# A change to a kernel

A Trainium2 kernel in Tile. Each change is traced through the code before it is run; then its result is given, and at the end why.

## The inputs

From the reference program:

~~~python
D_MODEL = 1024
BATCH = 1
SEQ = 512
DEPTH = 2
N_A_LAYERS = DEPTH // 2
N_B_LAYERS = DEPTH - N_A_LAYERS
CONV_WIDTH = 31
HEAD_DIM = 64
N_HEADS = D_MODEL // HEAD_DIM
N_KV_HEADS = N_HEADS // 4
GROUP = N_HEADS // N_KV_HEADS
WINDOW = 128
BLOCK = 128
N_BUCKETS = 32
MAX_DISTANCE = 128
D_FF = -(-8 * D_MODEL // (3 * 256)) * 256
EPS = 1e-6
NEG_INF = -1e30
kernel_name = "yoco_conformer_swa_sink_hybrid"
_drawn_inputs = setup_inputs
def setup_inputs(seed: int = 0) -> dict:
    key = jax.random.key(seed)
    ks = jax.random.split(key, 24)
    f32 = jnp.float32
    D, HD, KVD = D_MODEL, N_HEADS * HEAD_DIM, N_KV_HEADS * HEAD_DIM
    nrm = lambda k, shape, scale: jax.random.normal(k, shape, f32) * scale
    gain = lambda k, shape: 1.0 + 0.05 * jax.random.normal(k, shape, f32)
    return {
        "x": jax.random.normal(ks[0], (BATCH, SEQ, D), f32),
        "norm_mix": gain(ks[1], (DEPTH, D)),
        "norm_ffn": gain(ks[2], (DEPTH, D)),
        "conv_w_pw1": nrm(ks[3], (N_A_LAYERS, D, 2 * D), D ** -0.5),
        "conv_b_pw1": nrm(ks[4], (N_A_LAYERS, 2 * D), 0.02),
        "conv_w_dw": nrm(ks[5], (N_A_LAYERS, CONV_WIDTH, D), CONV_WIDTH ** -0.5),
        "conv_b_dw": nrm(ks[6], (N_A_LAYERS, D), 0.02),
        "conv_ln_g": gain(ks[7], (N_A_LAYERS, D)),
        "conv_ln_b": nrm(ks[8], (N_A_LAYERS, D), 0.02),
        "conv_w_pw2": nrm(ks[9], (N_A_LAYERS, D, D), D ** -0.5),
        "conv_b_pw2": nrm(ks[10], (N_A_LAYERS, D), 0.02),
        "norm_kv": gain(ks[11], (D,)),
        "w_kv": nrm(ks[12], (D, 2 * KVD), D ** -0.5),
        "w_q": nrm(ks[13], (N_B_LAYERS, D, HD), D ** -0.5),
        "w_o": nrm(ks[14], (N_B_LAYERS, HD, D), HD ** -0.5),
        "sinks": nrm(ks[15], (N_B_LAYERS, N_HEADS), 0.5),
        "rel_bias": nrm(ks[16], (N_BUCKETS, N_HEADS), 0.5),
        "ffn_w_up": nrm(ks[17], (DEPTH, D, 2 * D_FF), D ** -0.5),
        "ffn_w_down": nrm(ks[18], (DEPTH, D_FF, D), D_FF ** -0.5),
        "norm_final": gain(ks[19], (D,)),
    }
def setup_inputs(seed=0):
    import zlib
    import numpy as np
    out = dict(_drawn_inputs(seed))
    spreads = {}
    factors = {'conv_b_pw1': 3.659, 'conv_ln_b': 4.162, 'norm_kv': 4.739, 'sinks': 8.0}
    for name, (base, spread) in spreads.items():
        noise = np.random.default_rng([zlib.crc32(name.encode()), seed]).standard_normal(out[name].shape)
        drawn = base * np.exp(spread * noise) if base else spread * noise
        out[name] = __import__('jax').numpy.asarray(drawn.astype(out[name].dtype))
    for name, factor in factors.items():
        out[name] = (out[name] * factor).astype(out[name].dtype)
    return out
~~~

## The kernel

This version passes the check below. Parts that the changes do not touch are left out, as marked.

~~~python
from contextlib import ExitStack, nullcontext
import numpy as np
import concourse.bass as bass
import concourse.tile as tile
from concourse import mybir
from concourse.masks import make_identity
from concourse._compat import with_exitstack
F32 = mybir.dt.float32
F32R = mybir.dt.float32r
AF = mybir.ActivationFunctionType
ALU = mybir.AluOpType
PSUM = bass.MemoryType.PSUM
DRAM = bass.MemoryType.DRAM
P = 128
D = 1024
S = 512
FF = 2816
KT = D // P
FT = FF // P
TAPS = 31
PAD = TAPS - 1
NH = 16
HD = 64
NBLK = S // P
BAND = 2 * P
NBUCKET = 32
EPS = 1e-6
# ... lines 28 to 38 stand in the diff
_c = 0
for _n, _k in (("mix0", 8), ("mix1", 8), ("ffn0", 8), ("ffn1", 8), ("b1", 16), ("bdw", 8),
               ("lng", 8), ("lnb", 8), ("b2", 8), ("kv", 8), ("fin", 8)):
    PARAM_COLS[_n] = _c
    _c += _k
NPARAM = _c
def chunk_plan():
    plan = []
    def pw2():
        for g in range(2):
            for kp in range(KT // 2):
                plan.append(("pw2", kp, g))
    def ffn(layer, lo, hi):
        for pair in range(lo, hi):
            for half in range(2):
                for which in range(2):
                    plan.append(("up", layer, pair, half, which))
# ... lines 56 to 64 stand in the diff
    ffn(0, *HALVES0[1])
    for part in range(2):
        for half in range(2):
            plan.append(("kv", part, half))
    for g in range(2):
        for kp in range(KT // 2):
            plan.append(("q", kp, g))
    for part in range(2):
        for g in range(2):
            for kp in range(2):
                plan.append(("o", part * 2 + kp, g))
    ffn(1, *HALVES1[0])
# ... lines 77 to 83 stand in the diff
    q = w["w_q"][0][:, HEAD_COLS]
    o = w["w_o"][0][HEAD_COLS, :]
    for i, c in enumerate(CHUNKS):
        if c[0] == "pw1":
            t = w["conv_w_pw1"][0][:, c[1] * P:(c[1] + 1) * P].reshape(KT, P, P)
        elif c[0] in ("kv", "up"):
            if c[0] == "kv":
                src, half, col = w["w_kv"], c[2], c[1] * 256
            else:
                src, half, col = w["ffn_w_up"][c[1]], c[3], c[4] * FF + c[2] * 256
            t = src[half * 512:(half + 1) * 512, col:col + 256].reshape(4, P, 256)
        else:
            src = {"pw2": w["conv_w_pw2"][0], "q": q, "o": o}.get(c[0])
            if src is None:
                src = w["ffn_w_down"][c[1]]
            kp, g = c[-2], c[-1]
            t = src[kp * 256:(kp + 1) * 256, g * 512:(g + 1) * 512].reshape(2, P, 512)
        out[i].reshape(P, t.shape[0], t.shape[2])[...] = t.transpose(1, 0, 2)
    return out
def lay_params(w):
    vecs = {
        "mix0": w["norm_mix"][0], "mix1": w["norm_mix"][1],
        "ffn0": w["norm_ffn"][0], "ffn1": w["norm_ffn"][1],
        "b1": w["conv_b_pw1"][0], "bdw": w["conv_b_dw"][0],
        "lng": w["conv_ln_g"][0], "lnb": w["conv_ln_b"][0],
        "b2": w["conv_b_pw2"][0], "kv": w["norm_kv"], "fin": w["norm_final"],
    }
    return np.concatenate([vecs[n].reshape(-1, P) for n in PARAM_COLS]).T.copy()
def band_onehot():
    dist = np.arange(128)
    half = NBUCKET // 2
    ratio = np.log(np.maximum(dist, 1).astype(np.float32) / half) / np.float32(np.log(128 / half))
    large = np.minimum(half + (ratio * (NBUCKET - half)).astype(np.int32), NBUCKET - 1)
    bucket = np.where(dist < half, dist, large)
# ... lines 118 to 124 left out
def hybrid_trunk(ctx: ExitStack, tc: tile.TileContext, xT, W, prm_in, wdw_in, sinks, relb, onehot, outT):
    nc = tc.nc
    cpool = ctx.enter_context(tc.tile_pool(name="const", bufs=1))
    quads = ctx.enter_context(tc.tile_pool(name="quads", bufs=11))
    wpool = ctx.enter_context(tc.tile_pool(name="wts", bufs=3))
    tmp = ctx.enter_context(tc.tile_pool(name="tmp", bufs=5))
    small = ctx.enter_context(tc.tile_pool(name="small", bufs=4))
    ps = ctx.enter_context(tc.tile_pool(name="ps", bufs=8, space=PSUM))
    dpool = ctx.enter_context(tc.tile_pool(name="dram", bufs=1, space=DRAM))
    ctr = [0]
    def uid(s):
        ctr[0] += 1
        return f"{s}{ctr[0]}"
    def bank():
        return ps.tile([P, 512], F32, tag="bank", name=uid("bank"))
    def quad(dt=F32R):
        return quads.tile([P, 4, 512], dt, tag="quad", name=uid("quad"))
    def temp():
        return tmp.tile([P, 512], F32, tag="tmp", name=uid("tmp"))
    def f32(ap):
        return ap.bitcast(F32)
    stream = {"dma": 0, "split": 0, "use": 0}
    raws, splits = {}, {}
    DMA_AHEAD, SPLIT_AHEAD = 6, 2
    lo_engine = [nc.vector]
    def load(upto):
        while stream["dma"] < min(len(PLAN), upto):
            i = stream["dma"]
            r = wpool.tile([P, 1024], F32, tag="raw", name=uid("raw"), bufs=4)
            nc.sync.dma_start(r, W[CHUNK_AT[PLAN[i]]])
            raws[i] = r
            stream["dma"] += 1
    def advance():
        u = stream["use"]
        load(u + DMA_AHEAD)
        while stream["split"] < min(len(PLAN), u + SPLIT_AHEAD):
# ... lines 161 to 167 stand in the diff
            lo = wpool.tile([P, 1024], F32R, tag="wlo", name=uid("wlo"))
# ... lines 169 to 176 stand in the diff
                background.pop(0)
# ... lines 178 to 187 stand in the diff
        i = stream["use"]
# ... lines 189 to 198 stand in the diff
    class Act:
        def __init__(self, n, w=512):
            self.per = 2048 // w
            self.q = [tuple(quads.tile([P, self.per, w], F32R, tag="quad", name=uid("quad")) for _ in range(2))
                      for _ in range(-(-n // self.per))]
# ... lines 204 to 220 stand in the diff
    nc.gpsimd.memset(ones_c, 1.0)
    ones_m = cpool.tile([P, P], F32, tag="ones_m", name="ones_m")
    nc.gpsimd.memset(ones_m, 1.0)
    mean_m = cpool.tile([P, P], F32, tag="mean_m", name="mean_m")
    nc.gpsimd.memset(mean_m, 1.0 / D)
    mhalf = cpool.tile([P, 4], F32, tag="mhalf", name="mhalf")
    nc.gpsimd.memset(mhalf, -0.5)
    def col(name, i):
        c = PARAM_COLS[name] + i
# ... lines 230 to 246 stand in the diff
                self.eng.tensor_add(sq, self.acc, sq)
                self.acc = sq
        def step1(self):
            if self.stage:
# ... lines 251 to 259 stand in the diff
            nc.gpsimd.tensor_tensor(self.rs[:, 0:n], ms[:, 0:n], mhalf[:, 0:n], op=ALU.pow)
            self.diag = temp()[:, 0:self.w]
            nc.vector.tensor_mul(self.diag.rearrange("p (n q) -> p n q", n=n),
                                 ident.unsqueeze(1).to_broadcast([P, n, P]),
                                 self.rs[:, 0:n].unsqueeze(2).to_broadcast([P, n, P]))
        def step2(self):
            self.step1()
# ... lines 267 to 276 stand in the diff
        nc.scalar.mul(dst[0], src, g)
        nc.vector.scalar_tensor_tensor(dst[1], src, g, f32(dst[0]), op0=ALU.mult, op1=ALU.subtract)
    def split(dst, src):
        nc.scalar.copy(dst[0], src)
# ... lines 281 to 288 stand in the diff
            if ci == nk - 1:
# ... lines 290 to 297 stand in the diff
                on_step()
                on_step()
    def ffn_part(layer, part, xg, tok, rms, on_h=None):
        lo, hi = (HALVES0, HALVES1)[layer][part]
# ... lines 302 to 308 stand in the diff
                    order = [(k, m) for k in range(4) for m in range(2)]
                    if half == 1:
                        order = [(k, m) for m in range(2) for k in range(4)]
# ... lines 312 to 318 stand in the diff
            for m in range(2):
                t1, t2 = temp()[:, 0:w], temp()[:, 0:w]
                nc.vector.tensor_mul(t1, banks[m], rs_bc)
                nc.scalar.activation(t1, t1, AF.Silu)
                nc.vector.tensor_mul(t2, banks[2 + m], rs_bc)
# ... lines 324 to 330 stand in the diff
                t = h[g * 4 + m][:, tok]
                nc.vector.tensor_add(t, banks[m], t)
                if on_h is not None:
                    on_h(g * 4 + m)
    class Next:
        def __init__(self, gains, x=None, bc=None, tok=ALL):
            self.gains, self.tok = gains, tok
            self.x, self.rms = x, None
            self.bc = bc
        def on_h(self, i):
            if self.x is None:
                self.x = {self.gains[0]: Act(KT)}
            if self.rms is None:
                self.bc = new_bc() if self.bc is None else self.bc
                self.rms = Rms(self.bc, self.tok)
            g = self.gains[0]
            split_scaled(cut(self.x[g][i], self.tok), h[i][:, self.tok], col(g, i))
            self.rms.add(h[i][:, self.tok])
        def later(self):
            for g in self.gains[1:]:
                self.x[g] = Act(KT)
# ... lines 352 to 598 stand in the diff
        pw2(h0.z, n0)
        ffn_part(0, 0, x0["ffn0"], HALF[0], n0.rms)
        flush()
        n1 = Next(("ffn0",), x0, bc0, HALF[1])
        pw2(h1.z, n1)
        ffn_part(0, 0, x0["ffn0"], HALF[1], n1.rms)
    class Both:
        def step1(self):
            pass
        def step2(self):
            return bc0
    nxt = Next(("kv", "mix1"))
    with tc.tile_pool(name="attn", bufs=2) as at:
        bias = at.tile([P, NH, BAND], F32, tag="bias", name="bias", bufs=1)
        lhs = at.tile([NBUCKET + 1, NH], F32, tag="lhs", name="lhs", bufs=1)
        oh = at.tile([NBUCKET + 1, 3 * P], F32, tag="oh", name="oh", bufs=1)
        sk = at.tile([P, NH], F32, tag="sk", name="sk", bufs=1)
        nc.sync.dma_start(sk, sinks.to_broadcast([P, NH]))
        nc.sync.dma_start(lhs[0:NBUCKET, :], relb)
        nc.sync.dma_start(oh, onehot)
        nc.vector.memset(lhs[NBUCKET:NBUCKET + 1, :], NEG)
        pf = bank()
        nc.tensor.matmul(pf[0:NH, 0:3 * P], lhs, oh, start=True, stop=True)
        fs = at.tile([NH, 3 * P], F32, tag="fs", name="fs", bufs=1)
        nc.vector.tensor_copy(fs, pf[0:NH, 0:3 * P])
        fd = dpool.tile([P, NH, 3 * P], F32, tag="fd", name="fd")
        nc.sync.dma_start(fd.rearrange("q h k -> h q k"), fs.unsqueeze(1).to_broadcast([NH, P, 3 * P]))
        nc.sync.dma_start(bias, bass.AP(tensor=fd.tensor, offset=fd.offset + 127,
                                        ap=[[NH * 3 * P - 1, P], [3 * P, NH], [1, BAND]]))
        ffn_part(0, 1, x0["ffn0"], ALL, Both(), nxt.on_h)
        x, rms = nxt.x, nxt.rms
        background.append(nxt.later())
        rate[0] = 2
        xkv = x["kv"]
        kq = quads.tile([P, 2, 2, 512], F32R, tag="quad", name="kq")
        vq = quads.tile([P, 2, 4, 256], F32R, tag="quad", name="vq")
        kb = [bank() for _ in range(2)]
        for half in range(2):
            whi, wlo = get("kv", 0, half)
            for k in range(4):
                for m in range(2):
                    sl = slice(m * P, (m + 1) * P)
                    mm3(kb[m], (whi[:, k, sl], wlo[:, k, sl]), xkv[half * 4 + k],
                        half == 0 and k == 0, half == 1 and k == 3)
        rms.step1()
        vb = [bank() for _ in range(4)]
        for half in range(2):
            whi, wlo = get("kv", 1, half)
            for k in range(4):
                xh, xl = xkv[half * 4 + k]
                for n in range(4):
                    ts = slice(n * P, (n + 1) * P)
                    mm3(vb[n][:, 0:256], (xh[:, ts], xl[:, ts]), (whi[:, k, :], wlo[:, k, :]),
                        half == 0 and k == 0, half == 1 and k == 3)
            if half == 0:
                rs_bc = rms.step2()
                rs = rms.rs
                for m in range(2):
                    t = temp()
                    nc.vector.tensor_mul(t, kb[m], rs_bc)
                    split((kq[:, 0, m, :], kq[:, 1, m, :]), t)
        flush()
        rate[0] = 0
        for n in range(4):
            t = temp()
            nc.vector.tensor_scalar(t[:, 0:256], vb[n][:, 0:256], rs[:, n:n + 1], None, op0=ALU.mult)
            split((vq[:, 0, n, :], vq[:, 1, n, :]), t[:, 0:256])
        qs = [None, None]
        os_ = [None, None]
        def q_evac(g, banks):
            qs[g] = (quad(), quad())
            for m in range(4):
                t = temp()
                nc.vector.scalar_tensor_tensor(t, banks[m], HD ** -0.5, rs_bc, op0=ALU.mult, op1=ALU.mult)
                split((qs[g][0][:, m, :], qs[g][1][:, m, :]), t)
        def unit(gp, g, n):
            off = HD * g
            rows = slice(off, off + HD)
            qt = slice(n * P, (n + 1) * P)
            k0 = max(n - 1, 0) * P
            nk = 1 if n == 0 else 2
            w = nk * P
            head0 = gp * 8 + g * 4
            sc = at.tile([P, 4, BAND], F32, tag="sc", name=uid("sc"))
            m4 = small.tile([P, 4], F32, tag="m4", name=uid("m4"))
            for hp in range(2):
                pb = bank().rearrange("p (a b) -> p a b", a=2)
                for e in range(2):
# ... lines 687 to 689 left out
                    mm3(pb[:, e, :], (qh, ql), (kh, kl), True, True)
                for e in range(2):
                    j = hp * 2 + e
                    nc.vector.tensor_tensor_reduce(
                        sc[:, j, 0:w], pb[:, e, 0:w], bias[:, head0 + j, BAND - w:BAND],
                        op0=ALU.add, op1=ALU.max, scale=1.0, scalar=sk[:, head0 + j:head0 + j + 1],
                        accum_out=m4[:, j:j + 1])
            yield
            nm = small.tile([P, 4], F32, tag="nm", name=uid("nm"))
            nc.vector.tensor_scalar(nm, m4, -1.0, None, op0=ALU.mult)
            es = small.tile([P, 4], F32, tag="es", name=uid("es"))
            nc.vector.tensor_sub(es, sk[:, head0:head0 + 4], m4)
            nc.scalar.activation(es, es, AF.Exp)
            sm = small.tile([P, 4], F32, tag="sm", name=uid("sm"))
            for j in range(4):
                nc.scalar.activation(sc[:, j, 0:w], sc[:, j, 0:w], AF.Exp, bias=nm[:, j:j + 1],
# ... lines 706 to 708 left out
            for j in range(4):
                nc.gpsimd.tensor_scalar(sc[:, j, 0:w], sc[:, j, 0:w], sm[:, j:j + 1], 0.0,
                                        op0=ALU.mult, op1=ALU.add)
            yield
            pts = []
            for kb_ in range(nk):
                pt = bank()
                for j in range(4):
                    nc.tensor.transpose(pt[:, j * P:(j + 1) * P], sc[:, j, kb_ * P:(kb_ + 1) * P], ident)
                hi = at.tile([P, 512], F32R, tag="pth", name=uid("pth"), bufs=2)
                lo = at.tile([P, 512], F32R, tag="ptl", name=uid("ptl"), bufs=2)
                nc.scalar.copy(hi, pt)
                nc.vector.tensor_sub(lo, pt, f32(hi))
                pts.append((hi, lo))
            yield
            po = bank()
            for kb_ in range(nk):
                blk = k0 // P + kb_
                vs = slice(gp * P, (gp + 1) * P)
                mm3(po, (vq[:, 0, blk, vs], vq[:, 1, blk, vs]), pts[kb_], kb_ == 0, kb_ == nk - 1)
            src = po[rows, :].rearrange("p (j q) -> p j q", j=4)
            if os_[gp] is None:
                os_[gp] = (quad(), quad())
            nc.scalar.copy(os_[gp][0][rows, :, qt], src)
            nc.vector.tensor_sub(os_[gp][1][rows, :, qt], src, f32(os_[gp][0][rows, :, qt]))
            yield
        def pipeline(gp):
            units = [unit(gp, g, n) for n in range(NBLK) for g in range(2)]
            done = 0
            for t in range(len(units) + 3):
                for d in (3, 2, 1, 0):
                    if 0 <= t - d < len(units):
                        next(units[t - d])
                yield
        def drain(it):
            for _ in it:
                pass
        xq = x["mix1"]
        banks = [bank() for _ in range(4)]
        down_group([(("q", kp, 0), 2 * kp) for kp in range(4)], lambda kt: xq[kt], banks)
        q_evac(0, banks)
        p0 = pipeline(0)
        banks = [bank() for _ in range(4)]
        down_group([(("q", kp, 1), 2 * kp) for kp in range(4)], lambda kt: xq[kt], banks,
                   on_step=lambda: next(p0, None))
        q_evac(1, banks)
# ... lines 755 to 757 left out
        for part in range(2):
            for g in range(2):
                banks = [bank() for _ in range(4)]
                down_group([(("o", part * 2 + kp, g), 2 * kp) for kp in range(2)],
                           lambda kt: (os_[part][0][:, kt, :], os_[part][1][:, kt, :]), banks,
                           on_step=(lambda: next(p1, None)) if part == 0 else None)
                for m in range(4):
                    i = g * 4 + m
                    nc.vector.tensor_add(h[i], banks[m], h[i])
# ... lines 767 to 773 left out
    rs_bc = fin.step2()
# ... lines 775 to 782 left out
def kernel(**inputs):
# ... lines 784 to 797 left out
    args = [nc.dram_tensor(n, a.shape, mybir.dt.from_np(a.dtype), kind="ExternalInput").ap()
            for n, a in arrays.items()]
    args.append(nc.dram_tensor("out_0_dram", (KT, P, S), F32, kind="ExternalOutput").ap())
# ... lines 801 to 805 left out
~~~

## The check

Each version is built for the chip and then run in the instruction-level simulator with its race detector on. The run must end, and the outputs must be finite and agree with the reference within bounds. A version can fail by a data race, a semaphore race, a deadlock, NaN or inf, wrong values, a read of memory that it has not written, or a refusal by the build. The simulator fills memory that was never written with NaN and refuses most reads of bytes that still belong to an earlier tile. Tile gives a tile its slot at its first write; tiles of one tag take their slots in the order in which the code first writes them, while other ready work may be reordered; a deadlock over slots is found when the kernel is built. The race detector takes semaphore waits and drains, with what follows from them, as order. Queue order serves between TensorE's matmuls and transposes, except in the row-tile case below; on another engine it does not order a compute instruction's write after an earlier compute instruction's read, whatever the distance. It also counts as data races, when nothing orders them, two engines on one PSUM bank and 32-partition quadrant, reads included; two matmuls from different row tiles of one tiling mode into one bank and quadrant; and two Pool instructions in which different Q7 cores both read or both write the same 16 partitions, the cores being counted from each operand's start partition. A wait on an engine's compute instruction covers its earlier compute instructions. Most reads of SBUF or PSUM bytes last written under another tensor's name are refused, padding included.

## Change 1, to the kernel above

~~~diff
--- before.py
+++ after.py
@@ -28,11 +28,7 @@
 NEG = -1e30
 HALVES0 = ((0, 8), (8, 11))
 HALVES1 = ((0, 6), (6, 11))
-CONV0 = ((0, 14, 17),) * 6 + ((0, 12, 19), (16, 0, 15))
-FULL = {("pw1", ct) for ct in range(0, KT, 2)}
-CONV1 = ((0, 18, 13),) * 8
-RATE = 2.3
-DIAGS = 1
+N_POOL = (12, 18)
 Q_HEADS = [g * 8 + s * 4 + j for g in range(2) for j in range(4) for s in range(2)]
 HEAD_COLS = np.concatenate([np.arange(h * HD, (h + 1) * HD) for h in Q_HEADS])
 PARAM_COLS = {}
@@ -56,9 +52,6 @@
         for g in range(2):
             for kp in range(lo, hi):
                 plan.append(("down", layer, kp, g))
-    for ct in range(KT):
-        plan.append(("pw1", ct))
-        plan.append(("pw1", KT + ct))
     for _ in range(2):
         pw2()
         ffn(0, *HALVES0[0])
@@ -77,7 +70,8 @@
     ffn(1, *HALVES1[1])
     return plan
 PLAN = chunk_plan()
-CHUNKS = list(dict.fromkeys(PLAN))
+NATIVE = {i for i in range(PLAN.index(("up", 0, 0, 0, 0)))}
+CHUNKS = [("pw1", w * KT + ct) for ct in range(KT) for w in range(2)] + list(dict.fromkeys(PLAN))
 CHUNK_AT = {c: i for i, c in enumerate(CHUNKS)}
 def lay_weights(w):
     out = np.empty((len(CHUNKS), P, 1024), np.float32)
@@ -161,7 +155,7 @@
             i = stream["split"]
             r = raws.pop(i)
             stream["split"] += 1
-            if PLAN[i] in FULL:
+            if i in NATIVE:
                 splits[i] = (r, None)
                 continue
             hi = wpool.tile([P, 1024], F32R, tag="whi", name=uid("whi"))
@@ -169,8 +163,17 @@
             nc.scalar.copy(hi, r)
             lo_engine[0].tensor_sub(lo, r, f32(hi))
             splits[i] = (hi, lo)
-    background = []
-    rate = [0]
+    jobs, background, rate, seen = [], [], [0], [0]
+    def job(gen, n, g0, g1):
+        jobs.append([gen, n, g0, g1, 0])
+    def pace():
+        g = seen[0] = seen[0] + 1
+        for j in list(jobs):
+            while j[4] < j[1] * (g - j[2]) / (j[3] - j[2]):
+                j[4] += 1
+                if next(j[0], "end") == "end":
+                    jobs.remove(j)
+                    break
     def tick(n):
         while n > 0 and background:
             if next(background[0], "end") == "end":
@@ -178,10 +181,15 @@
             else:
                 n -= 1
     def flush():
+        for j in jobs:
+            for _ in j[0]:
+                pass
+        jobs.clear()
         tick(1 << 30)
     due = [0.0]
     def get(*key):
         advance()
+        pace()
         due[0] += rate[0]
         tick(int(due[0]))
         due[0] -= int(due[0])
@@ -189,10 +197,13 @@
         assert PLAN[i] == key, (PLAN[i], key)
         stream["use"] += 1
         hi, lo = splits.pop(i)
-        n = {"pw1": 8, "kv": 4, "up": 4}.get(key[0], 2)
+        n = {"kv": 4, "up": 4}.get(key[0], 2)
         sh = dict(a=n)
         return tuple(w and w.rearrange("p (a b) -> p a b", **sh) for w in (hi, lo))
     def mm3(out, w, x, start, stop):
+        if w[1] is None:
+            nc.tensor.matmul(out, w[0], x, start=start, stop=stop)
+            return
         nc.tensor.matmul(out, w[0], x[0], start=start, stop=False)
         nc.tensor.matmul(out, w[0], x[1], start=False, stop=False)
         nc.tensor.matmul(out, w[1], x[0], start=False, stop=stop)
@@ -204,17 +215,27 @@
         def __getitem__(self, i):
             a, b = self.q[i // self.per]
             return a[:, i % self.per, :], b[:, i % self.per, :]
-    h = [cpool.tile([P, 512], F32, tag=f"h{i}", name=f"h{i}") for i in range(KT)]
+    ALL = slice(0, S)
+    HALF = (slice(0, 256), slice(256, 512))
+    hT = cpool.tile([P, KT, S], F32, tag="h", name="h")
+    h = [hT[:, i, :] for i in range(KT)]
     prm = cpool.tile([P, NPARAM], F32, tag="prm", name="prm")
+    wdw = cpool.tile([P, KT, TAPS], F32, tag="wdw", name="wdw")
+    w1 = [quads.tile([P, 2, KT, P], F32, tag="quad", name=uid("w1")) for _ in range(KT)]
+    def load_x(tok):
+        for i in range(0, KT, 2):
+            nc.sync.dma_start(hT[:, i:i + 2, tok], xT[i:i + 2, :, tok].rearrange("k p s -> p k s"))
+    def load_w1(ct):
+        for w in range(2):
+            nc.sync.dma_start(w1[ct][:, w].rearrange("p a b -> p (a b)"), W[CHUNK_AT["pw1", w * KT + ct]])
+    load_x(HALF[0])
     nc.sync.dma_start(prm, prm_in)
-    nc.sync.dma_start(h[0], xT[0])
-    load(1)
-    for i in range(1, KT):
-        nc.sync.dma_start(h[i], xT[i])
-        if i == 3:
-            load(2)
-    wdw = cpool.tile([P, KT, TAPS], F32, tag="wdw", name="wdw")
+    load_w1(0)
     nc.sync.dma_start(wdw, wdw_in)
+    load_x(HALF[1])
+    load_w1(1)
+    for ct in range(2, KT):
+        load_w1(ct)
     ident = cpool.tile([P, P], F32, tag="ident", name="ident")
     make_identity(nc, ident)
     ones_c = cpool.tile([P, 1], F32, tag="ones_c", name="ones_c")
@@ -230,17 +251,26 @@
         return prm[:, c:c + 1]
     warm = small.tile([P, 4], F32, tag="warm", name="warm")
     nc.scalar.copy(warm, mhalf)
-    ALL = slice(0, S)
-    HALF = (slice(0, 256), slice(256, 512))
+    def sums(st, t, n, first, last):
+        for i in range(n):
+            nc.tensor.matmul(st[:, i:i + 1], t[:, i * P:(i + 1) * P], ones_c,
+                             start=first and i == 0, stop=last and i == n - 1)
     class Rms:
-        def __init__(self, bc, tok=ALL, eng=None):
+        def __init__(self, bc, tok=ALL, on_pe=False):
             self.acc = None
             self.bc, self.tok, self.w = bc, tok, tok.stop - tok.start
-            self.eng = eng or nc.gpsimd
+            self.eng = nc.gpsimd
+            self.on_pe, self.st, self.n = on_pe, None, 0
             self.stage = 0
         def add(self, t):
             sq = temp()[:, 0:self.w]
             nc.scalar.square(sq, t)
+            if self.on_pe:
+                if self.st is None:
+                    self.st = bank()
+                sums(self.st, sq, self.w // P, self.n == 0, self.n == KT - 1)
+                self.n += 1
+                return
             if self.acc is None:
                 self.acc = sq
             else:
@@ -251,9 +281,10 @@
                 return
             self.stage = 1
             n = self.w // P
-            st = bank()
-            for i in range(n):
-                nc.tensor.matmul(st[:, i:i + 1], self.acc[:, i * P:(i + 1) * P], ones_c, start=True, stop=True)
+            st = self.st
+            if st is None:
+                st = bank()
+                sums(st, self.acc, n, True, True)
             ms = small.tile([P, 4], F32, tag="ms", name=uid("ms"))
             nc.vector.tensor_scalar(ms[:, 0:n], st[:, 0:n], 1.0 / D, EPS, op0=ALU.mult, op1=ALU.add)
             self.rs = small.tile([P, 4], F32, tag="rs", name=uid("rs"))
@@ -267,10 +298,13 @@
             if self.stage == 2:
                 return self.bc[:, self.tok]
             self.stage = 2
+            nc.scalar.copy(self.bc[:, self.tok], self.spread())
+            return self.bc[:, self.tok]
+        def spread(self):
+            self.step1()
             pb = bank()[:, 0:self.w]
             nc.tensor.matmul(pb, ones_m, self.diag, start=True, stop=True)
-            nc.scalar.copy(self.bc[:, self.tok], pb)
-            return self.bc[:, self.tok]
+            return pb
     def new_bc():
         return tmp.tile([P, 512], F32, tag="rsbc", name=uid("rsbc"), bufs=2)
     def split_scaled(dst, src, g):
@@ -281,8 +315,17 @@
         nc.vector.tensor_sub(dst[1], src, f32(dst[0]))
     def cut(pair, tok):
         return pair[0][:, tok], pair[1][:, tok]
+    def accs(w):
+        if w == 512:
+            return [bank() for _ in range(4)]
+        return [b[:, e * w:(e + 1) * w] for b in (bank(), bank()) for e in range(2)]
+    def opens(m, w):
+        return w == 512 or m % 2 == 0
+    def closes(m, w):
+        return w == 512 or m % 2 == 1
     def down_group(keys, act_of, banks, on_step=None):
         nk = len(keys)
+        w = banks[0].shape[-1]
         for ci, (key, kts) in enumerate(keys):
             whi, wlo = get(*key)
             order = [(k, m) for k in range(2) for m in range(4)]
@@ -290,8 +333,8 @@
                 order = [(k, m) for m in range(4) for k in range(2)]
             for k, m in order:
                 sl = slice(m * P, (m + 1) * P)
-                mm3(banks[m], (whi[:, k, sl], wlo[:, k, sl]), act_of(kts + k),
-                    ci == 0 and k == 0, ci == nk - 1 and k == 1)
+                mm3(banks[m], (whi[:, k, sl], wlo and wlo[:, k, sl]), act_of(kts + k),
+                    ci == 0 and k == 0 and opens(m, w), ci == nk - 1 and k == 1 and closes(m, w))
                 if on_step is not None and ci < nk - 1 and m == 3:
                     on_step()
             if on_step is not None and ci == nk - 1:
@@ -302,7 +345,7 @@
         w = tok.stop - tok.start
         hid = Act(2 * (hi - lo), w)
         for pair in range(lo, hi):
-            banks = [bank()[:, 0:w] for _ in range(4)]
+            banks = accs(w)
             for half in range(2):
                 for which in range(2):
                     whi, wlo = get("up", layer, pair, half, which)
@@ -312,7 +355,7 @@
                     for k, m in order:
                         sl = slice(m * P, (m + 1) * P)
                         mm3(banks[which * 2 + m], (whi[:, k, sl], wlo[:, k, sl]), cut(xg[half * 4 + k], tok),
-                            half == 0 and k == 0, half == 1 and k == 3)
+                            half == 0 and k == 0 and opens(m, w), half == 1 and k == 3 and closes(m, w))
                     if half == 0 and which == 1:
                         rms.step1()
             rs_bc = rms.step2()
@@ -324,7 +367,7 @@
                 nc.gpsimd.tensor_mul(t2, t1, t2)
                 split(hid[2 * (pair - lo) + m], t2)
         for g in range(2):
-            banks = [bank()[:, 0:w] for _ in range(4)]
+            banks = accs(w)
             down_group([(("down", layer, kp, g), 2 * (kp - lo)) for kp in range(lo, hi)],
                        lambda kt: hid[kt], banks)
             for m in range(4):
@@ -352,247 +395,133 @@
                 for i in range(KT):
                     split_scaled(self.x[g][i], h[i], col(g, i))
                     yield
-    r0 = Rms(new_bc())
-    xr = Act(KT)
     xg = [q[:, i, :] for q in (quad(F32), quad(F32)) for i in range(4)]
-    for i in range(KT):
-        nc.vector.tensor_scalar(xg[i], h[i], col("mix0", i), None, op0=ALU.mult)
-        split(xr[i], xg[i])
-        if i == 0:
-            advance()
-    for i in range(KT):
-        r0.add(h[i])
+    inv_m = cpool.tile([P, P], F32, tag="inv_m", name="inv_m")
+    nc.gpsimd.memset(inv_m, 1.0 / D)
+    W2 = 256
+    def norm_in(hf):
+        tok = HALF[hf]
+        rms = Rms(None, tok, on_pe=True)
+        for i in range(KT):
+            rms.add(h[i][:, tok])
+        pb = rms.spread()
+        for i in range(KT):
+            nc.vector.scalar_tensor_tensor(xg[i][:, tok], h[i][:, tok], col("mix0", i), pb,
+                                           op0=ALU.mult, op1=ALU.mult)
     with tc.tile_pool(name="conv", bufs=2) as cv:
-        a_pad = []
-        def pw1(ct):
-            pa, pg = bank(), bank()
-            def project(out, w, tok):
+        a_pad = [cv.tile([P, PAD + S], F32, tag=f"apad{ct}", name=uid("apad"), bufs=1) for ct in range(KT)]
+        for a in a_pad:
+            nc.gpsimd.memset(a[:, 0:PAD], 0.0)
+        def pw1(hf, ct):
+            tok = HALF[hf]
+            pb = bank()
+            for w in range(2):
                 for k in range(KT):
-                    if w[1] is None:
-                        nc.tensor.matmul(out[:, tok], w[0][:, k, :], xg[k][:, tok], start=k == 0, stop=k == KT - 1)
+                    last = nc.tensor.matmul(pb[:, w * W2:(w + 1) * W2], w1[ct][:, w, k, :], xg[k][:, tok],
+                                            start=k == 0, stop=k == KT - 1)
+            sig = temp()[:, 0:W2]
+            nc.scalar.activation(sig, pb[:, W2:2 * W2], AF.Sigmoid, bias=col("b1", KT + ct))
+            nc.vector.scalar_tensor_tensor(a_pad[ct][:, PAD + tok.start:PAD + tok.stop], pb[:, 0:W2], col("b1", ct),
+                                           sig, op0=ALU.add, op1=ALU.mult)
+            return last
+        class Half:
+            def __init__(self, hf, after=()):
+                self.hf, self.after, self.last = hf, after, ()
+                self.y = quads.tile([P, KT, W2], F32, tag="quad", name=uid("y"))
+            def taps(self, ct):
+                n_pool = N_POOL[self.hf]
+                a = a_pad[ct][:, self.hf * W2:(self.hf + 1) * W2 + PAD]
+                yt = self.y[:, ct, :]
+                def tap(j):
+                    return wdw[:, ct, j:j + 1]
+                nd = TAPS - n_pool
+                c = bank()[:, 0:W2]
+                acc, pi = None, 0
+                for i in range(nd):
+                    while pi * nd < n_pool * (i + 1):
+                        j = nd + pi
+                        pr = cv.tile([P, W2], F32, tag="pr", name=uid("pr"), bufs=8)
+                        on_act = nc.scalar.mul(pr, a[:, j:j + W2], tap(j))
+                        if acc is not None:
+                            nc.gpsimd.tensor_add(pr, acc, pr)
+                        acc = pr
+                        pi += 1
+                    src = a[:, i:i + W2]
+                    if i == 0:
+                        nc.vector.tensor_scalar(c, src, tap(i), col("bdw", ct), op0=ALU.mult, op1=ALU.add)
                     else:
-                        mm3(out[:, tok], (w[0][:, k, :], w[1][:, k, :]), cut(xr[k], tok), k == 0, k == KT - 1)
-            if ct < KT - 1:
-                project(pa, get("pw1", ct), ALL)
-                project(pg, get("pw1", KT + ct), ALL)
-                flush()
-                gate(ct, pa, pg, ALL)
-            else:
-                wa, wg = get("pw1", ct), get("pw1", KT + ct)
-                flush()
-                for tok in HALF:
-                    qa, qg = (pa, pg) if tok.start == 0 else (bank(), bank())
-                    project(qa, wa, tok)
-                    project(qg, wg, tok)
-                    gate(ct, qa, qg, tok)
-                    if tok.start == 0:
+                        on_dve = nc.vector.scalar_tensor_tensor(yt if i == nd - 1 else c, src, tap(i), c,
+                                                       op0=ALU.mult, op1=ALU.add)
+                    yield
+                on_pool = nc.gpsimd.tensor_add(yt, yt, acc)
+                self.last = on_act.ins, on_dve.ins, on_pool.ins
+            def conv(self):
+                for p in range(0, KT, 2):
+                    pair = [self.taps(p), self.taps(p + 1)]
+                    while pair:
+                        with ExitStack() as st:
+                            for ins in self.after:
+                                st.enter_context(tc.issue_after(ins))
+                            pair = [g for g in pair if next(g, "end") != "end"]
                         yield
-        def gate(ct, pa, pg, tok):
-            w = tok.stop - tok.start
-            if tok.start == 0:
-                a = cv.tile([P, PAD + S], F32, tag=f"apad{ct}", name=uid("apad"), bufs=1)
-                nc.gpsimd.memset(a[:, 0:PAD], 0.0)
-                a_pad.append(a)
-            a = a_pad[ct][:, PAD + tok.start:PAD + tok.stop]
-            sig, ta = temp()[:, 0:w], temp()[:, 0:w]
-            rs_bc = r0.step2()[:, tok]
-            nc.vector.tensor_mul(sig, pg[:, tok], rs_bc)
-            nc.vector.tensor_mul(ta, pa[:, tok], rs_bc)
-            nc.scalar.activation(sig, sig, AF.Sigmoid, bias=col("b1", KT + ct))
-            nc.vector.scalar_tensor_tensor(a, ta, col("b1", ct), sig, op0=ALU.add, op1=ALU.mult)
-        dwhi = cv.tile([P, KT * TAPS], F32R, tag="dwhi", name="dwhi", bufs=1)
-        dwlo = cv.tile([P, KT * TAPS], F32R, tag="dwlo", name="dwlo", bufs=1)
-        neg_mean = cpool.tile([P, P], F32, tag="neg_mean", name="neg_mean")
-        nc.gpsimd.memset(neg_mean, -1.0 / P)
-        split((dwhi, dwlo), wdw.rearrange("p a b -> p (a b)"))
-        last_dg = [quads.tile([P, CONV0[KT - 1][0], P], F32R, tag="quad", name=uid("dgq")) for _ in range(2)]
-        def prebuild():
-            n = CONV0[KT - 1][0]
-            for j in range(0, n, 4):
-                w = min(4, n - j)
-                i = (KT - 1) * TAPS + j
-                for dst, src in zip(last_dg, (dwhi, dwlo)):
-                    nc.vector.tensor_mul(dst[:, j:j + w, :], ident.unsqueeze(1).to_broadcast([P, w, P]),
-                                         f32(src[:, i:i + w]).unsqueeze(2).to_broadcast([P, w, P]))
-        def diag(ct, j):
-            if ct == KT - 1:
-                return [q[:, j, :] for q in last_dg]
-            pair = []
-            for nm, src in (("dhi", dwhi), ("dlo", dwlo)):
-                t = cv.tile([P, P], F32R, tag=nm, name=uid(nm), bufs=DIAGS)
-                i = ct * TAPS + j
-                nc.scalar.mul(t, ident, f32(src[:, i:i + 1]))
-                pair.append(t)
-            return pair
-        W2 = 256
-        class Conv:
-            def __init__(self, ct, hf, n_pe, n_pool, n_dve):
-                assert n_pe + n_pool + n_dve == TAPS
-                self.a = a_pad[ct][:, hf * W2:(hf + 1) * W2 + PAD]
-                self.ct, self.n_pe, self.n_pool = ct, n_pe, n_pool
-            def tap(self, j):
-                return wdw[:, self.ct, j:j + 1]
-            def main(self, shift, after):
-                a, n_pool = self.a, self.n_pool
-                taps_d = list(range(self.n_pe + n_pool, TAPS))
-                nd = len(taps_d)
-                self.c = [cv.tile([P, W2], F32, tag=f"c{e}", name=uid("c")) for e in range(2)]
-                self.acc, pi = None, 0
-                for i, j in enumerate(taps_d):
-                    if after is not None and i < 2:
-                        ctx2 = tc.issue_after(after)
-                    else:
-                        ctx2 = nullcontext()
-                    while pi * nd < n_pool * (i + 1):
-                        jp = self.n_pe + pi
-                        pr = cv.tile([P, W2], F32, tag="pr", name=uid("pr"), bufs=4)
-                        nc.scalar.mul(pr, a[:, jp:jp + W2], self.tap(jp))
-                        if self.acc is not None:
-                            nc.gpsimd.tensor_add(pr, self.acc, pr)
-                        self.acc = pr
-                        pi += 1
-                    src, ci = a[:, j:j + W2], self.c[i % 2]
-                    with ctx2:
-                        if i == 0:
-                            nc.vector.tensor_scalar(ci, src, self.tap(j), col("bdw", self.ct),
-                                                    op0=ALU.mult, op1=ALU.add)
-                        elif i == 1 and shift is None:
-                            nc.vector.tensor_scalar(ci, src, self.tap(j), None, op0=ALU.mult)
-                        else:
-                            nc.vector.scalar_tensor_tensor(ci, src, self.tap(j), shift if i == 1 else ci,
-                                                           op0=ALU.mult, op1=ALU.add)
-                    if i == 0 and self.n_pe:
-                        self.ax = [cv.tile([P, PAD + W2], F32R, tag=f"a{e}", name=uid("ax"), bufs=1) for e in range(2)]
-                        split(self.ax, a)
-                        self.dg = [diag(self.ct, k) for k in range(self.n_pe)]
-                    yield
-            def finish(self, yt):
-                c, acc = self.c, self.acc
-                if self.n_pe:
-                    pc = bank()[:, 0:W2]
-                    for j in range(self.n_pe):
-                        mm3(pc, self.dg[j], cut(self.ax, slice(j, j + W2)), j == 0, j == self.n_pe - 1)
-                    nc.vector.tensor_add(c[0], c[0], c[1])
-                    if acc is not None:
-                        nc.vector.tensor_add(c[0], acc, c[0])
-                    nc.vector.tensor_add(yt, pc, c[0])
+            def norm(self, split_z):
+                pm = bank()[:, 0:W2]
+                for ct in range(KT):
+                    nc.tensor.matmul(pm, inv_m, self.y[:, ct, :], start=ct == 0, stop=ct == KT - 1)
+                yield
+                rms = Rms(None, HALF[self.hf], on_pe=True)
+                for ct in range(KT):
+                    yt = self.y[:, ct, :]
+                    nc.vector.tensor_sub(yt, yt, pm)
+                    rms.add(yt)
+                    if ct % 2:
+                        yield
+                rms.step1()
+                yield
+                pb = rms.spread()
+                if split_z:
+                    zz = Act(KT, W2)
+                    self.z = [zz[i] for i in range(KT)]
                 else:
-                    nc.gpsimd.tensor_add(c[0], c[0], acc)
-                    nc.gpsimd.tensor_add(yt, c[0], c[1])
-        class Half:
-            def __init__(self, hf, after=None):
-                self.hf, self.after = hf, after
-                self.y = quads.tile([P, KT, W2], F32, tag="quad", name=uid("y"))
-                self.sum = self.sqsum = self.shift = None
-            def accumulate(self, name, acc, t, eng):
-                if acc is None:
-                    return t
-                r = cv.tile([P, W2], F32, tag=name, name=uid(name))
-                eng.tensor_add(r, acc, t)
-                return r
-            def main(self, ct, counts):
-                self.cv = Conv(ct, self.hf, *counts)
-                yield from self.cv.main(self.shift, self.after)
-            def finish(self, ct):
-                yt = self.y[:, ct, :]
-                self.cv.finish(yt)
-                if ct == 0:
-                    return
-                if ct == 1:
-                    y0 = self.y[:, 0, :]
-                    pm = bank()[:, 0:W2]
-                    nc.tensor.matmul(pm, neg_mean, y0, start=True, stop=True)
-                    self.shift = cv.tile([P, W2], F32, tag="shift", name=uid("shift"), bufs=1)
-                    nc.scalar.copy(self.shift, pm)
-                    nc.vector.tensor_add(y0, y0, self.shift)
-                    nc.vector.tensor_add(yt, yt, self.shift)
-                    self.sum = y0
-                    self.sqsum = cv.tile([P, W2], F32, tag="sqsum", name=uid("sqsum"))
-                    nc.scalar.square(self.sqsum, y0)
-                sq = temp()[:, 0:W2]
-                nc.scalar.square(sq, yt)
-                last = ct == KT - 1
-                self.sum = self.accumulate("ysum", self.sum, yt, nc.vector if last else nc.gpsimd)
-                self.sqsum = self.accumulate("sqsum", self.sqsum, sq, nc.vector)
-            def norm(self):
-                bg = self.hf > 0
-                st = bank()
-                for n in range(2):
-                    for e, src in enumerate((self.sum, self.sqsum)):
-                        c = 2 * e + n
-                        nc.tensor.matmul(st[:, c:c + 1], src[:, n * P:(n + 1) * P], ones_c, start=True, stop=True)
-                mv = small.tile([P, 4], F32, tag="mv", name=uid("mv"))
-                nc.vector.tensor_scalar(mv, st[:, 0:4], 1.0 / D, None, op0=ALU.mult)
-                m2 = small.tile([P, 2], F32, tag="m2", name=uid("m2"))
-                nc.vector.tensor_mul(m2, mv[:, 0:2], mv[:, 0:2])
-                var = small.tile([P, 2], F32, tag="var", name=uid("var"))
-                nc.vector.scalar_tensor_tensor(var, mv[:, 2:4], EPS, m2, op0=ALU.add, op1=ALU.subtract)
-                if bg:
-                    yield
-                rr = small.tile([P, 4], F32, tag="rr", name=uid("rr"))
-                nc.gpsimd.tensor_tensor(rr[:, 0:2], var, mhalf[:, 0:2], op=ALU.pow)
-                nc.vector.tensor_mul(rr[:, 2:4], mv[:, 0:2], rr[:, 0:2])
-                if bg:
-                    yield
-                dg = temp()
-                nc.vector.tensor_mul(dg.rearrange("p (n q) -> p n q", n=4),
-                                     ident.unsqueeze(1).to_broadcast([P, 4, P]),
-                                     rr.unsqueeze(2).to_broadcast([P, 4, P]))
-                if bg:
-                    yield
-                pb = bank()
-                nc.tensor.matmul(pb, ones_m, dg, start=True, stop=True)
-                if bg:
-                    yield
-                self.z = z = Act(KT, 256)
+                    zz = quads.tile([P, KT, W2], F32, tag="quad", name=uid("z"))
+                    self.z = [zz[:, i, :] for i in range(KT)]
                 for i in range(KT):
-                    t = temp()[:, 0:256]
-                    nc.vector.tensor_mul(t, self.y[:, i, :], pb[:, 0:256])
-                    sub = nc.vector.tensor_sub(t, t, pb[:, 256:512])
-                    if i == 3:
-                        self.gate_ins = sub
+                    t = temp()[:, 0:W2] if split_z else self.z[i]
+                    nc.vector.tensor_mul(t, self.y[:, i, :], pb)
                     nc.scalar.activation(t, t, AF.Silu, scale=col("lng", i), bias=col("lnb", i))
-                    split(z[i], t)
+                    if split_z:
+                        split(self.z[i], t)
                     yield
         def pw2(z, nxt):
             for g in range(2):
-                banks = [bank()[:, 0:256] for _ in range(4)]
+                banks = accs(W2)
                 down_group([(("pw2", kp, g), 2 * kp) for kp in range(KT // 2)], lambda kt: z[kt], banks)
                 for m in range(4):
                     i = g * 4 + m
                     t = h[i][:, nxt.tok]
                     nc.vector.scalar_tensor_tensor(t, banks[m], col("b2", i), t, op0=ALU.add, op1=ALU.add)
                     nxt.on_h(i)
+        norm_in(0)
         h0 = Half(0)
-        rate[0] = 7
+        n_first = (KT // 2) * (TAPS - N_POOL[0] + 1)
+        ln = h0.norm(False)
         for ct in range(KT):
-            if ct > 0:
-                background.append(h0.main(ct - 1, CONV0[ct - 1]))
-            steps = pw1(ct)
-            next(steps, None)
-            if ct > 0:
-                h0.finish(ct - 1)
-            if ct == 1:
-                prebuild()
-        rate[0] = 0
-        last = h0.main(KT - 1, CONV0[KT - 1])
-        next(last)
-        next(steps, None)
-        nc.scalar.activation(warm, a_pad[KT - 1][:, PAD + S - 4:], AF.Silu)
-        for _ in last:
+            last = pw1(1, ct).ins
+            pace()
+            if ct == KT - 3:
+                flush()
+                with tc.issue_after(last):
+                    next(ln)
+            elif ct == KT - 2:
+                with tc.issue_after(last):
+                    for _ in range(5):
+                        next(ln)
+        for _ in ln:
             pass
-        h0.finish(KT - 1)
-        for _ in h0.norm():
-            pass
-        h1 = Half(1, h0.gate_ins.ins)
-        def second():
-            for ct in range(KT):
-                yield from h1.main(ct, CONV1[ct])
-                h1.finish(ct)
-                yield
-            yield from h1.norm()
-        background.append(second())
-        rate[0] = RATE
+        h1 = Half(1, h0.last)
+        base = seen[0]
+        job(h1.conv(), (KT // 2) * (TAPS - N_POOL[1] + 1), base, base + 46)
+        job(h1.norm(True), 15, base + 46, base + 56)
         x0 = {"ffn0": Act(KT)}
         bc0 = new_bc()
         n0 = Next(("ffn0",), x0, bc0, HALF[0])
~~~

### Trace

1. The hunks in order.
 - Constants: CONV0, CONV1, FULL, RATE and DIAGS go; `N_POOL = (12, 18)` comes.
 - Plan: pw1 leaves PLAN and is put in front of CHUNKS. NATIVE holds the plan indices before the first `("up", 0, 0, 0, 0)`.
 - Split: native chunks keep `(r, None)` from tag raw.
 - Jobs: `job`, `pace` and the new `flush` run generators.
 - `mm3` gains a one-matmul form.
 - Setup: `hT` [128,8,512]; eight `w1` quads; new DMA order.
 - Rms: `on_pe`, `sums`, `spread`.
 - `accs`, `opens`, `closes`: two 256-column groups share one bank.
 - down_group and ffn_part use them.
 - Front end: `norm_in`, `a_pad`, `pw1(hf, ct)`, a new Half (`taps`, `conv`, `norm`), pw2, and the driver.

2. Native chunks. PLAN now starts with one pw2() of 8 chunks and then ffn, so NATIVE = {0..7}. The second pw2 is split. First half: `ln = h0.norm(False)` makes `self.z` a list of F32 APs, and `mm3` with `w[1] is None` passes raw F32 with F32 z. Second half: `h1.norm(True)` makes an Act and `w[1]` is set. The forms agree.

3. Shared bank at w = 256. Can a `start` erase its neighbour's partial sum? In down_group with ci = 0 the order is k outer, so (k0,m0) starts with True and clears the bank's bits, then (k0,m1) with `opens(1,256)` False finds clear bits and overwrites. Banks 2 and 3 repeat this in the second bank. nk is 4 for pw2 and 8 or 3 in the ffn, so the m-outer order is never also ci = 0. The last write is m = 1, k = 1, with stop True. This is the idiom the Trainium skill allows in "PSUM — Partial Sum Buffer": first_mm only on the first matmul issued there, disjoint columns. In ffn_part, half 0 is k outer as well, and half 1 is m outer with no start. The sums stay whole.

4. `sums` with on_pe. ct = 0: column 0 starts, column 1 finds a clear bit and overwrites. ct = 1..7: both add. `last` is met at self.n == 7, column 1. In pw1, the w = 1 group starts after w = 0 has finished; only bits are cleared, and the data of columns 0..255 stays. Both close.

5. Quads. w1 takes 8 slots, xg takes 2, h0.y would be the eleventh of bufs=11. The z quad of h0 is a twelfth and takes the slot of a w1 quad once its pw1 is finished. Each is 2048 fp32 = 8192 bytes. No slot question arises before the reads treated below.

6. Who writes xg? `xg = [q[:, i, :] for q in (quad(F32), quad(F32)) ...]` has 512 columns per entry. The old `nc.vector.tensor_scalar(xg[i], h[i], ...)` over all columns is removed. The only new writer is `norm_in(hf)`, which writes `xg[i][:, tok]` with tok = HALF[hf]. In the driver the only call is `norm_in(0)`, covering columns 0..255. Is `norm_in(1)` elsewhere? The hunk header gives 133 new lines, and the printed new side, from `for i in range(KT):` to `n0 = Next(...)`, counts 133, so nothing is hidden in it. The next lines after the hunk are `x0`-based pw2 calls. Columns 256..511 of xg have no writer.

7. Who reads them? The driver's first loop trip is ct = 0: `last = pw1(1, ct).ins`. There tok = slice(256,512), and k = 0 issues matmul(pb[:, 0:256], w1[0][:,0,0,:], xg[0][:, 256:512]). Those bytes of the quad were never written under this name. Being among the first tiles of that tag, the slots carry no older data; the simulator's fill is NaN. The middle trip ct = 4 and the last ct = 7 read the same columns. The read is certain on every schedule.

8. Who writes h0.y? Ahead of `norm`, which reads it and then rewrites it in place by `nc.vector.tensor_sub(yt, yt, pm)`, `self.y` is written in `taps` by `yt if i == nd - 1 else c` and by `on_pool = nc.gpsimd.tensor_add(yt, yt, acc)`. `taps` runs only out of `conv`. The driver computes `n_first` and never uses it; no `job(h0.conv(), ...)` stands there. At ct = 5, `flush()` finds jobs empty, then `next(ln)` issues matmul(pm, inv_m, self.y[:, 0, :]). This tile has had no write at all, so it has not even received a slot. A second certain read of unwritten memory, possibly met while building.

9. a_pad. The memset covers columns 0..29. pw1(0, ct) is never called, so columns 30..285 have no writer; pw1(1) writes 286..541. h1's taps take `a_pad[ct][:, 256:542]`, so 256..285 are unwritten there too. The removed `gate` wrote both halves, and nothing replaces the first. `h0.last` stays `()`, so h1 gets an empty `after`, which is harmless.

10. Remaining places. `taps` in h1: nd = 31-18 = 13, n_pool 18; the while loop gives 18 pr tiles over 13 trips, and DVE taps 0..12 plus ACT taps 13..30 cover 31. c is a PSUM tile touched by DVE alone, legal for one PSUM input; the Pool adds use SBUF only. `on_act` and `on_dve` are set before use. Job arithmetic: 4·14 = 56 steps for conv over 46 gets, norm 15 over 10; flush drains in order, conv first. These are sound in themselves.

11. Weighing. Three regions lack writers ahead of their readers: xg's second half, all of h0.y, and a_pad's first half. Each is read on every schedule. In program order the xg read at pw1(1, 0) comes first; the y read may stop the build, as a tile read before any write. Either is a read of unwritten memory. The forecast is a failure by reading memory never written.

Verdict before the run: it reads memory that it has not written, or goes out of bounds (chance of passing: 2 in 100).

### Result

The version read memory that it had not written, or went out of bounds.

~~~text
RuntimeError: Attempt to read data for sbuf tensor quad9_127 (id: 23) accessed memory that's uninitialized
~~~

## Trying a fix

Steps 6 and 7 found this fault: quad9 is the first xg quad, read by pw1(1, 0) with columns 256..511 unwritten. Steps 8 and 9 name two more unwritten regions. The driver must call pw1(0, ct), queue h0.conv() and call norm_in(1), all before the second-half loop.

~~~diff
--- before.py
+++ after.py
@@ -505,4 +505,9 @@
         h0 = Half(0)
         n_first = (KT // 2) * (TAPS - N_POOL[0] + 1)
+        job(h0.conv(), n_first, 1, 2 * KT - 2)
+        for ct in range(KT):
+            pw1(0, ct)
+            pace()
+        norm_in(1)
         ln = h0.norm(False)
         for ct in range(KT):
~~~

All three regions gain writers ahead of their readers. The conv job has 80 steps over 13 counts: 7 steps after pw1(0, 1), 25 after pw1(0, 4), so no pair of taps is traced before its two a_pad tiles are written; flush() ends it before ln reads y. New risks are a cycle from issue_after, since h0.last is no longer empty, and PSUM slots: two banks stay with the taps across several projections, leaving six. Values of the never-run first half are a smaller risk. Chance of passing: 83 in 100.

The patched version passed the check.

The pass confirms that the driver lacked calls and that the change's own helpers supply them; the patched version was not run on a chip. The patch cures the fault: `xg`, `a_pad` and `h0.y` get their missing writers, and no part of the change is given up. With `h0.last` filled, the `issue_after` edges on `h1` are built as well. No run tested the three additions one by one, and no further place shows the slip.

## Why change 1 failed

The deciding rule is the check's: a version may not read memory that it has not written. No wait or schedule can satisfy such a read when no line writes the bytes.

Before the change, the removed `nc.vector.tensor_scalar(xg[i], h[i], ...)` wrote every column of each entry, and the removed `gate` filled both halves of `a_pad`.

A chip would be harmed too: by the code, the second half of the projection would take whatever bytes SBUF held, and the first half's convolution would not be computed.

The trace in hindsight. Steps 6 and 7 decided it, and the message agrees with them.

Step 3 is false in "8 or 3 in the ffn": among the printed calls only `HALVES0[0]` runs at 256 columns, so nk is 8. The 3 belongs to a call with `ALL`, 512 columns wide. The calls of layer 1, whose nk are 6 and 5, stand in left-out lines. Its conclusion on the shared bank stands.

Steps 8 and 11 left open whether the `h0.y` read would stop the build; the run reported the `xg` read instead. The missing writers of steps 8 and 9 are real by the code, though their reads were not reported. The patched version has neither: it queues `h0.conv()` and calls `pw1(0, ct)` for all eight ct.

To carry over. When a rewrite splits work into token halves run by helpers with a half index, list for each half every call that writes a buffer and every call that reads it. A generator or helper defined but never called for one half, or a count such as `n_first` never used, may point to a missing writer.
